# A change to a kernel

A Trainium2 kernel in raw Bass. Each change is traced through the code before it is run; then its result is given, and at the end why.

## The inputs

From the reference program:

~~~python
D_MODEL = 1024
BATCH = 1
SEQ = 512
DEPTH = 1
CHUNK = 64
EPS = 1e-6
RWKV_HEAD = 64
RWKV_HEADS = 8
RWKV_WIDTH = RWKV_HEADS * RWKV_HEAD
DECAY_LORA = 64
ICLR_LORA = 64
GATE_LORA = 128
GN_EPS = 64e-5
MLSTM_HEADS = 4
MLSTM_DK = 64
MLSTM_DV = 128
MLSTM_QK = MLSTM_HEADS * MLSTM_DK
MLSTM_WIDTH = MLSTM_HEADS * MLSTM_DV
CONV_WIDTH = 4
GATE_SOFTCAP = 15.0
MIX_WIDTH = RWKV_WIDTH + MLSTM_WIDTH
RWKV_COLS = 3 * RWKV_WIDTH + DECAY_LORA + ICLR_LORA + GATE_LORA
MLSTM_COLS = 2 * MLSTM_QK + 2 * MLSTM_WIDTH + 2 * MLSTM_HEADS
IN_COLS = RWKV_COLS + MLSTM_COLS
N_GROUPS = 4
EXPERTS_PER_GROUP = 8
N_EXPERTS = N_GROUPS * EXPERTS_PER_GROUP
TOP_K = 2
D_EXPERT = 256
D_CONV = D_MODEL
CONV_WIDTH_2 = 31
SSM_EXPAND = 2
D_INNER = SSM_EXPAND * D_MODEL
HEAD_DIM = 64
N_SSM_HEADS = D_INNER // HEAD_DIM
D_STATE = 128
SSM_CONV_WIDTH = 4
D_XBC = D_INNER + 2 * N_GROUPS * D_STATE
D_FF = ((8 * D_MODEL // 3 + 255) // 256) * 256
NORM_EPS = 1e-6
LN_EPS = 1e-5
def setup_inputs(seed=0):
    out = dict(first_inputs(seed))
    for name, value in second_inputs(seed + 1).items():
        if name != "x":
            out[name + "_2"] = value
    return out
def setup_inputs(seed=0):
    import zlib
    import numpy as np
    out = dict(_drawn_inputs(seed))
    spreads = {}
    factors = {'ada_b': 4.462,
     'mix_norm_w': 7.935,
     'rwkv_w_up': 22.04,
     'rwkv_k_k': 200.0,
     'rwkv_k_a': 4.494,
     'rwkv_gn_w': 64.0,
     'rwkv_gn_b': 200.0,
     'mlstm_conv_b': 200.0,
     'mlstm_i_b': 64.0,
     'mlstm_hn_w': 64.0,
     'ffn_norm_w': 31.816,
     'moe_b_group': 64.0,
     'moe_b_router': 64.0,
     'b_ada_mix_2': 5.571,
     'conv_dw_b_2': 8.0,
     'conv_ln_w_2': 3.976,
     'conv_ln_b_2': 35.732,
     'ssm_conv_b_2': 8.0,
     'd_skip_2': 8.0,
     'ssm_norm_w_2': 3.068,
     'b_ada_ffn_2': 4.781,
     'rwkv_w0': 8.0,
     'mlstm_conv_w': 8.0,
     'mlstm_f_b': 8.0}
    for name, (base, spread) in spreads.items():
        noise = np.random.default_rng([zlib.crc32(name.encode()), seed]).standard_normal(out[name].shape)
        drawn = base * np.exp(spread * noise) if base else spread * noise
        out[name] = __import__('jax').numpy.asarray(drawn.astype(out[name].dtype))
    for name, factor in factors.items():
        out[name] = (out[name] * factor).astype(out[name].dtype)
    return out
~~~

## The kernel

This version passes the check below. Parts that the changes do not touch are left out, as marked.

~~~python
from contextlib import ExitStack
import numpy as np
import concourse.bass as bass
from concourse import mybir
ALU = mybir.AluOpType
ACT = mybir.ActivationFunctionType
F32 = mybir.dt.float32
F32R = mybir.dt.float32r
AX = mybir.AxisListType
P = 128
T = 512
D = 1024
KD = D // P
TT = T // P
RING = 6
MORE = 18
UNIT = 8 * P
PAD = 4
TP = T + PAD
RW = 4
R_TILES = 14
M_TILES = 12
# ... lines 23 to 29 left out
MOE_FIRST = 34
# ... lines 31 to 70 left out
MOD_LATE = 40
MOD_OUT = 64
MOD_RING = 4
FIRST = 6
SH_M, SC_M, G_M, SH_F, SC_F, G_F = (8 * i for i in range(6))
# ... lines 76 to 216 left out
class Steps:
    def __init__(self, engine, semaphore):
        self.engine, self.semaphore, self.count = engine, semaphore, 0
    def mark(self, instruction):
        instruction.then_inc(self.semaphore, 1)
        self.count += 1
    def wait(self):
        self.engine.wait_ge(self.semaphore, self.count)
def two_block_program(nc, x_d, w_d, mod_w_d, c_d, col_d, con_d, sma_d, lora_d, combine_d, h_d, y_d, table_d, x_kept_d, out_d):
    with ExitStack() as ctx:
        signals = {}
        def S(name):
            while name in GOES_ON:
                name = GOES_ON[name][0]
            if name not in signals:
                signals[name] = ctx.enter_context(nc.semaphore(name))
            return signals[name]
        def at_count(name, n):
            semaphore = S(name)
            while name in GOES_ON:
                name, before = GOES_ON[name]
                n = n + before
            return semaphore, n
# ... lines 240 to 243 left out
        def halves(name, over, offset, *shape):
            return nc.alloc_sbuf_tensor_at(name, [P, *shape], F32R, offset=base[over] + 4 * offset)
        ring = sb("ring", [P, RING, UNIT])
        xT = sb("xT", [P, KD, T])
# ... lines 248 to 251 left out
        mod = sb("mod", [P, 96])
        late = sb("late", [P, 3, D])
# ... lines 254 to 261 left out
        arena = sb("arena", [P, AW])
        bank = [ctx.enter_context(nc.psum_tensor(f"bank{b}", [P, T], F32)) for b in range(8)]
        def area(offset, *shape):
            n = int(np.prod(shape))
            assert offset + n <= AW, (offset, n)
            v = arena[:, offset:offset + n]
            if len(shape) == 2:
                v = v.rearrange("p (a b) -> p a b", a=shape[0])
            if len(shape) == 3:
                v = v.rearrange("p (a b c) -> p a b c", a=shape[0], b=shape[1])
            return v
# ... lines 273 to 276 left out
        def row_to_all(row, rows, lo=0):
# ... lines 278 to 286 left out
        silu_c = late[:, 0, :]
        LATE_SLOTS = [(0, late[:, 1, :], 128), (1, late[:, 2, :], 256), ("_a", arena[:, 0:D], 0), ("_b", arena[:, D:2 * D], 0)]
        OUT_SLOTS = [(0, late[:, 1, :], 224), (1, late[:, 2, :], 352), ("_out", arena[:, 8192:8192 + D], 0)]
        lora_up, g_up = late[:, 1, 0:512], late[:, 1, 512:D]
        router_b = sma[:, SMA["router_b"]:SMA["router_b"] + 36]
        hi_ring_1 = [halves("hi_ring_1a", "arena", 23656, UNIT), halves("hi_ring_1b", "arena", 27752, UNIT)]
        hi_ring_2 = halves("hi_ring_2", "arena", AW - 2 * UNIT, 2, UNIT)
        SPLIT_1 = M_TILES + R_TILES + KD
        IN_UNITS = 14 * NG
        MIX_UNITS = IN_UNITS + 2 * KD
        MIX_FIRST = MOE_FIRST + MOE_UNITS
# ... lines 298 to 307 stand in the diff
                return hi_ring_2[:, u % 2, :]
            return hi_ffn[(u - FFN_FIRST) % 3]
        first_w = area(6192, FIRST, UNIT)
        first_lo_r = halves("first_lo", "arena", 6192, FIRST, UNIT)
        first_hi_r = halves("first_hi", "arena", 13416, FIRST, UNIT)
        early_ones = area(6192 + FIRST * UNIT, P)
        def mod_column(i):
            return i if i >= MOD_EARLY else (SC_M if i % 2 == 0 else SH_M) + i // 2
        in_h_hi_r = halves("in_h_hi", "xT", 0, KD, T)
        gates_lo_r = halves("gates_lo", "sma", SMA["gates"], 8, 8)
        gates_hi_r = ctx.enter_context(nc.sbuf_tensor("gates_hi", [P, 8, 8], F32R))
        ring_r = halves("lo_ring", "ring", 0, RING, UNIT)
# ... lines 320 to 339 left out
        def x_in(t, lo=0, n=T):
            return r_proj[:, t, PAD + lo:PAD + lo + n]
        at = {}
# ... lines 343 to 349 left out
        def m_rows(row, lo=0, n=T):
# ... lines 351 to 441 left out
        def act_q_k(act):
            for t in range(4):
                act.wait_ge(*at_count("m_conv", 16 + t - 3))
                act.activation(q_k[:, t, :], q_k[:, t, :], ACT.Silu, bias=column("mlstm_conv_b", t)).then_inc(S("q_k"), 1)
# ... lines 446 to 489 left out
        def dve_gate_rows(dve, steps):
# ... lines 491 to 507 left out
            dve.tensor_tensor(by_tile(m_rows(w_row)), by_tile(m_rows(max_row)), carried, ALU.subtract).then_inc(S("m_logs"), 1)
            dve.tensor_tensor(by_tile(m_rows(k_row)), by_tile(m_rows(g_row)), last_b, ALU.subtract).then_inc(S("m_logs"), 1)
            dve.tensor_tensor(m_small[0:MH, 8:8 + TT], m_last, m_small[0:MH, 4:4 + TT], ALU.subtract).then_inc(S("m_logs"), 1)
            dve.tensor_tensor(m_rows(f_row), m_rows(b_row), m_rows(max_row), ALU.subtract).then_inc(S("m_logs"), 1)
# ... lines 512 to 515 left out
        def dve_gate_cols(dve):
# ... lines 517 to 524 left out
            for h in range(MH):
                dve.wait_ge(*at_count("max_done", h + 1))
                for tt in range(TT):
                    dve.tensor_scalar(decay[:, tt, h * P:h * P + P], bank[at[("max", h)]][:, tt * P:tt * P + P],
                                      m_cols[:, tt * MH + h:tt * MH + h + 1], 0.0, ALU.subtract, ALU.max).then_inc(S("decay_arg"), 1)
# ... lines 530 to 594 left out
        sa = area(V0 + RW * T, 2, 512)
        u_tok = area(0, TT, 512)
# ... lines 597 to 603 stand in the diff
        prod = ring_words[:, 8 * 512:8 * 768].rearrange("p (q n) -> p q n", q=8)
        r_state = rstd[:, 1, 0:256].rearrange("p (n i) -> p n i", n=RW)
# ... lines 606 to 613 left out
        def n_prod(l, k, x):
# ... lines 615 to 621 stand in the diff
                mm(out[:, :], lora_up[0:64, n * P:n * P + P], r_proj[0:64, WA_TILE, PAD:TP]).then_inc(S("lora_done"), 1)
            for n in range(RW):
                out = take(("a_up", n), ("r_a", n + 1))
                mm(out[:, :], lora_up[64:128, n * P:n * P + P], r_proj[64:128, WA_TILE, PAD:TP]).then_inc(S("lora_done"), 1)
            for n in range(RW):
                out = take(("g_up", n), ("gate_r", n + 1))
                mm(out[:, :], g_up[:, n * P:n * P + P], r_proj[:, G_TILE, PAD:TP]).then_inc(S("lora_done"), 1)
# ... lines 629 to 707 left out
            pe.wait_ge(*at_count("unit_done", M_TILES + R_TILES))
# ... lines 709 to 768 left out
            for c in range(2 * TT):
# ... lines 770 to 787 left out
                pe.wait_ge(*at_count("sa", 2 * c + 2))
                pe.wait_ge(*at_count("y_state_done", c + 1))
                if c < 7:
                    for n in range(RW):
                        for par in range(2):
                            h = 2 * n + par
                            last = mm(new[c][64 * par:64 * par + 64, n * 64:n * 64 + 64], b_tok[rows, tt, h * 64:h * 64 + 64],
                                      sa[rows, tt % 2, h * 64:h * 64 + 64], False, True)
                    last.then_inc(S("new_state_done"), 1)
                for n in range(RW):
                    for par in range(2):
                        h, q = 2 * n + par, 2 * tt + par
                        mm(y[64 * par:64 * par + 64, n * 64:n * 64 + 64], sa[rows, tt % 2, h * 64:h * 64 + 64], r_b[rows, q, n * 64:n * 64 + 64], False, False)
# ... lines 801 to 804 left out
                last.then_inc(S("y_in_done"), 1)
                if c >= 2 and half == 0:
# ... lines 807 to 815 stand in the diff
            act.wait_ge(*at_count("y_mlstm", MH))
            for n in range(RW):
                act.wait_ge(*at_count("lora_done", n + 1))
                act.activation(rate[:, n, :], bank[at[("decay_up", n)]][:, :], ACT.Sigmoid, bias=column("rwkv_w0", n)).then_inc(S("rate"), 1)
            for n in range(RW):
                act.wait_ge(*at_count("lora_done", RW + n + 1))
                act.activation(b_in[:, n, :], bank[at[("a_up", n)]][:, :], ACT.Sigmoid, bias=column("rwkv_a0", n)).then_inc(S("r_a"), 1)
            for n in range(RW):
                act.wait_ge(*at_count("lora_done", 2 * RW + n + 1))
# ... lines 825 to 841 left out
            def product(l, k):
                for x, q in enumerate(chains(k)):
                    act.wait_ge(*at_count("ox_done", n_prod(l, k, x)))
                    if l > 1:
                        act.wait_ge(*at_count("xox_done", n_level(l - 1, k, x)))
# ... lines 847 to 852 stand in the diff
                    act.activation(ab[:, q, 256:512], bank[at[("bv", q)]][:, 0:256], ACT.Copy).then_inc(S("bv"), 1)
            product(1, 0)
            for s in range(20):
# ... lines 856 to 860 left out
                    act.activation(bonus[:, n, :], bonus[:, n, :], ACT.Identity, bias=column("rwkv_gn_b", n)).then_inc(S("bonus_b"), 1)
                if s >= 8:
                    turned((s - 8) // 4 + 1, s % 4)
            for k in range(4):
                for x, q in enumerate(chains(k)):
                    act.wait_ge(*at_count("u_done", 2 * k + x + 1))
                    act.activation(u_tok[:, q // 2, :].rearrange("p (n two d) -> p n two d", n=4, two=2)[:, :, q % 2, :],
                                   four(bank[at[("u", q)]][:, 0:256]), ACT.Copy).then_inc(S("u"), 1)
# ... lines 869 to 886 left out
            def upper(tt):
                act.wait_ge(*(at_count("y_rwkv", tt + 1) if tt < TT - 1 else at_count("y_last", 1)))
                act.activation(y_hi_r[:, 0:RW, tt * P:tt * P + P], y_rwkv[:, :, tt * P:tt * P + P], ACT.Copy).then_inc(S("y_hi"), 1)
            for n in range(MH):
                act.activation(y_hi_r[:, RW + n, :], y_mlstm[:, n, :], ACT.Copy).then_inc(S("y_hi"), 1)
# ... lines 892 to 900 stand in the diff
                    rate_out(c // 2 - 1)
                if c >= 4 and c % 2 == 0:
                    upper(c // 2 - 2)
# ... lines 904 to 910 stand in the diff
                dve.wait_ge(*at_count("shifted", t))
            else:
                dve.wait_ge(*at_count("pads", 2))
# ... lines 914 to 920 stand in the diff
            steps.mark(dve.tensor_scalar(gain[:, 0:4], col[:, COL["rwkv_k_a"]:COL["rwkv_k_a"] + 4], -1.0, 1.0, ALU.mult, ALU.add))
# ... lines 922 to 947 left out
            for n in range(RW):
                dve.tensor_tensor(rate[:, n, :], sums[:, n, :], rate[:, n, :], ALU.subtract).then_inc(S("rate_before"), 1)
# ... lines 950 to 973 left out
            dve.wait_ge(*at_count("unit_done", M_TILES + R_TILES))
# ... lines 975 to 977 left out
            for k in range(4):
                for x, q in enumerate(chains(k)):
# ... lines 980 to 985 stand in the diff
                for x, q in enumerate(chains(k)):
                    dve.wait_ge(*at_count("xox_done", n_level(l, k, x)))
                    dve.wait_ge(*at_count("inv", n_level(l - 1, k, x)))
                    dve.tensor_tensor(inv2[:, q, 0:n], inv2[:, q, 0:n], bank[at[("xx", l, q)]][:, 0:n], ALU.subtract).then_inc(S("inv"), 1)
# ... lines 990 to 995 stand in the diff
                    y = y_rwkv[:, n, tt * P:tt * P + P]
# ... lines 997 to 1004 left out
            for c in range(2 * TT):
                tt, half = divmod(c, 2)
                rows = slice(64 * half, 64 * half + 64)
                dve.wait_ge(*at_count("ws_done", c + 1))
                if tt >= 2 and half == 0:
                    dve.wait_ge(*at_count("y_in_done", 2 * tt - 2))
                for par in range(2):
                    by_par = lambda x: x.rearrange("p (n two d) -> p n two d", n=4, two=2)[:, :, par, :]
                    dve.scalar_tensor_tensor(by_par(sa[rows, tt % 2, :]), four(bank[at[("ws", c, par)]][rows, 0:256]), -1.0, by_par(u_tok[rows, tt, :]),
                                             ALU.mult, ALU.subtract).then_inc(S("sa"), 1)
# ... lines 1015 to 1020 left out
                if c >= 2 and half == 0:
# ... lines 1022 to 1030 stand in the diff
            steps.mark(dve.tensor_tensor(y, y, bonus[:, :, tt * P:tt * P + P], ALU.add))
            steps.wait()
            dve.wait_ge(*at_count("gate_r", RW))
# ... lines 1034 to 1040 stand in the diff
                        if l == 0:
                            pool.wait_ge(*at_count("pairs", q + 1))
                        elif l == 1:
                            pool.wait_ge(*at_count("xox_done", n_level(0, k, x)))
                        else:
                            pool.wait_ge(*at_count("ox_done", n_prod(l - 1, k, x)))
                        pool.tensor_tensor(four(level_t[:, q, :]), four(ab[:, q, 0:256]),
                                           constant("levels", l, 64).rearrange("p (a t) -> p a t", a=1).broadcast_to([P, 4, 64]), ALU.mult).then_inc(S("level"), 1)
            for n in range(MH):
                pool.wait_ge(*at_count("y_hi", n + 1))
# ... lines 1051 to 1058 stand in the diff
                pool.tensor_tensor(y, y, gate_r[:, :, tt * P:tt * P + P], ALU.mult).then_inc(S("y_rwkv"), 1)
                pool.wait_ge(*at_count("y_hi", MH + tt + 1))
                pool.tensor_tensor(y_rwkv_r[:, :, tt * P:tt * P + P], y, y_hi_r[:, 0:RW, tt * P:tt * P + P].bitcast(F32), ALU.subtract).then_inc(S("y_lo"), 1)
# ... lines 1062 to 1129 left out
        def pe_dense(pe, mm, weights):
# ... lines 1131 to 1134 left out
            def pair(p, turn, odd, first=False):
# ... lines 1136 to 1139 left out
                for j in range(4):
                    w = [weights(turn, odd, 2 * j + e) for e in range(2)]
                    for kk in range(2):
                        k = 2 * j + kk
                        for e in range(2):
                            for x in range(4):
                                last = mm(bank[4 * e + x][:, :], w[e][:, kk * 512 + x * P:kk * 512 + x * P + P], hT[:, k, :], k == 0, k == KD - 1)
                            if kk:
                                last.then_inc(S("unit_done"), 1)
                w = [weights(turn, odd, 8 + i) for i in range(4)]
                pe.wait_ge(*at_count("moe_act", p * 4 + 4))
                for n in range(KD):
                    for i in range(4):
                        f, e = divmod(i, 2)
                        last = mm(bank[n][:, :], w[i][:, n * P:n * P + P], expert_act[:, e, f, :], i == 0, i == 3)
                        if n == KD - 1:
                            last.then_inc(S("unit_done"), 1)
# ... lines 1157 to 1183 left out
        def act_dense(act):
# ... lines 1185 to 1190 left out
            def silu(p):
                act.wait_ge(*at_count("unit_done", p * PAIR_UNITS + (at["moe_units"] + 8)))
                for e in range(2):
                    for f in range(2):
                        act.activation(expert_silu[:, e, f, :], bank[4 * e + f][:, :], ACT.Silu).then_inc(S("moe_silu"), 1)
# ... lines 1196 to 1198 left out
        def dve_moe(dve, steps):
# ... lines 1200 to 1216 left out
            dve.tensor_tensor(exp_g[:, :, :], gl, wide(gm, NG), ALU.subtract).then_inc(S("group_arg"), 1)
# ... lines 1218 to 1517 left out
        def pe_mix2(pe, mm, flip, take, project, project_both, norm_add, rotation):
# ... lines 1519 to 1590 left out
            def dt_rows(k):
                hi, lo = h_tiles[k]
# ... lines 1593 to 2150 left out
        def dve_norm(dve, steps, name, weight, scale, in_place=False, between=None):
# ... lines 2152 to 2176 left out
        def act_upper(act, u):
            if u < FIRST:
                act.wait_ge(*at_count(f"landed{u}", 16))
                act.activation(first_hi_r[:, u, :], first_w[:, u, :], ACT.Copy).then_inc(S("split_hi"), 1)
                return
            act.wait_ge(*at_count(f"landed{u % RING}", n_landed(u)))
            if u >= MIX_FIRST + 4 or FIRST + 2 <= u < MIX_FIRST:
                act.wait_ge(*at_count("unit_done", u - 1))
            act.activation(hi_unit(u), ring[:, u % RING, :], ACT.Copy).then_inc(S("split_hi"), 1)
        def pool_lower(pool, first, count, before):
            def lower(u, done):
                pool.wait_ge(*at_count("split_hi", done))
                pool.tensor_tensor(ring_r[:, u % RING, :], ring[:, u % RING, :], hi_unit(u).bitcast(F32), ALU.subtract).then_inc(S("split"), 1)
            start = 0
            if first == FIRST:
                for j in range(RING):
                    lower(first + j, before + j + 1)
                    if j == 2:
                        pool.wait_ge(*at_count("unit_done", FIRST))
# ... lines 2196 to 2207 left out
        def pool_split(pool, first, count, before, homes=2):
            def split(u, landed, used, done):
                pool.wait_ge(*at_count(f"landed{u % RING}", landed))
                pool.wait_ge(*at_count("unit_done", used))
                hi, w = hi_unit(u), ring[:, u % RING, :]
                pool.tensor_tensor(hi, w, column("zero").broadcast_to([P, UNIT]), ALU.add).then_inc(S("split_hi"), 1)
                pool.wait_ge(*at_count("split_hi", done))
                pool.tensor_tensor(ring_r[:, u % RING, :], w, hi.bitcast(F32), ALU.subtract).then_inc(S("split"), 1)
            with pool.Fori(0, count // RING) as i:
                for j in range(RING):
                    u = first + j
                    split(u, i * 16 + n_landed(u), i * RING + (u + 1 - homes), i * RING + (before + j + 1))
            for j in range(count // RING * RING, count):
                u = first + j
                split(u, n_landed(u), u + 1 - homes, before + j + 1)
        def split_gates(pool):
# ... lines 2224 to 2226 left out
            pool.tensor_tensor(gates_lo_r[:, :, :], gates_w, gates_hi_r[:, :, :].bitcast(F32), ALU.subtract).then_inc(S("gates_lo"), 1)
        block = ctx.enter_context(nc.Block())
        @block.tensor
        def _(pe):
            unsplit = [FIRST]
            unit = [0]
            turn = [0]
            freed = [None] * 8
            def mm(out, lhsT, rhs, start=True, stop=True):
                return pe.matmul(out, lhsT, rhs, start=start, stop=stop, skip_group_check=True)
            def flip(out, x):
                return pe.matmul(out, x, ident, start=True, stop=True, is_transpose=True, skip_group_check=True)
            rotation = [8]
            def take(key, freed_by, b=None):
                if b is None:
                    b = turn[0] % rotation[0]
                    turn[0] = (b + 1) % rotation[0]
                if freed[b] is not None:
                    pe.wait_ge(*at_count(*freed[b]))
                freed[b] = freed_by
                at[key] = b
                return bank[b]
            def project_split(key, freed_by, rhs, ready, counts, b=None):
                out = None
                n = len(rhs)
                for u in range(-(-n // 8)):
                    w_hi, w_lo = (w.rearrange("p (k n) -> p k n", k=8) for w in (
                        hi_unit(unit[0]), ring_r[:, unit[0] % RING, :]))
                    unit[0] += 1
                    pe.wait_ge(*at_count("split", unit[0] - unsplit[0]))
                    if out is None:
                        out = take(key, freed_by, b)
                    for k in range(min(8, n - 8 * u)):
                        i = 8 * u + k
                        if counts:
                            pe.wait_ge(*(at_count(ready, counts[i]) if isinstance(counts[i], int) else at_count(*counts[i])))
                        hi, lo = rhs[i]
                        mm(out[:, :], w_hi[:, k, :], hi, i == 0, False)
                        mm(out[:, :], w_lo[:, k, :], hi, False, False)
                        last = mm(out[:, :], w_hi[:, k, :], lo, False, i == n - 1)
                    last.then_inc(S("unit_done"), 1)
                at[("unit",) + key] = unit[0]
            def project_both(keys, rhs, ready, beside=None):
# ... lines 2270 to 2274 left out
                pe.wait_ge(*at_count("split", unit[0] - unsplit[0]))
                for key, freed_by, b in keys:
                    outs.append(take(key, freed_by, b))
                for k in range(KD):
# ... lines 2279 to 2281 left out
                    hi, lo = rhs[k]
                    for out, (w_hi, w_lo) in zip(outs, pairs):
# ... lines 2284 to 2286 left out
                        if k == KD - 1:
                            last.then_inc(S("unit_done"), 1)
# ... lines 2289 to 2297 left out
            def first_units():
                outs = [take(("m", u), ("m_proj", u + 1)) for u in range(FIRST)]
                for k in range(KD):
                    hi, lo = h_tiles[k]
# ... lines 2302 to 2309 left out
                    for u in range(FIRST):
                        last = mm(outs[u][:, :], first_hi_r[:, u, w], lo, False, k == KD - 1)
                        if k == KD - 1:
                            last.then_inc(S("unit_done"), 1)
# ... lines 2314 to 2324 left out
            for i in range(2):
                out = take(("gate", i), ("gate_raw", i + 1))
                for k in range(KD):
                    w_hi, w_lo = (w[:, k, 4 * i:4 * i + 4] for w in (gates_hi_r, gates_lo_r))
                    hi, lo = h_tiles[k]
# ... lines 2330 to 2337 left out
            pe_v_turn(pe, flip, take)
            r_tiles(1, 2, 3)
            pe_gate_rows(pe, mm, take)
            pe_k_turn(pe, flip, take)
# ... lines 2342 to 2346 left out
                if tt < TT - 1:
                    pe_scores(pe, mm, take, tt + 1)
# ... lines 2349 to 2358 stand in the diff
                    norm_add("norm_ffn", out, n - 1)
            norm_add("norm_ffn", out, KD - 1)
            pe_moe(pe, mm, flip, take, unit, freed)
            norm_sum("norm_out", ("norm_out_std", 1))
            norm_sum("norm_mix2", ("norm_mix2_std", 1))
            at["first_split"] = unit[0]
            unsplit[0] = unit[0] - (SPLIT_1 - FIRST)
            rotation[0] = 6
            pe_mix2(pe, mm, flip, take, project_split, project_both, norm_add, rotation)
            pe_ffn2(pe, mm, take, project_split, project_both, norm_add)
            at["splits"] = unit[0] - at["first_split"]
        @block.sync
        def _(sp):
            def load_mod(i):
                if i < MOD_ARENA:
                    slot, into = i % MOD_RING, mod_ring[:, i % MOD_RING, :]
                    if i >= MOD_RING:
                        sp.wait_ge(*at_count("mod_used", i - MOD_RING + 1))
                elif i < MOD_LATE:
                    slot, into = 1, late[:, 2, :]
                    sp.wait_ge(*at_count("mod_used", i))
                elif i < MOD_OUT:
                    slot, into, _ = LATE_SLOTS[(i - MOD_LATE) % 4]
                    sp.wait_ge(*at_count("mod_used", max(MOD_LATE, i - 3)))
                else:
                    slot, into, _ = OUT_SLOTS[(i - MOD_OUT) % 3]
                    if i >= MOD_OUT + 3:
                        sp.wait_ge(*at_count("mod_used", i - 2))
                sp.dma_start(into, mod_w_d[mod_column(i)]).then_inc(S(f"mod_landed{slot}"), 16)
            def load_unit(u):
                if u >= 2 * RING:
                    sp.wait_ge(*at_count("unit_done", u - RING + 1))
                into = first_w[:, u, :] if u < FIRST else ring[:, u % RING, :]
                sp.dma_start(into, w_d[u]).then_inc(S(f"landed{u % RING}"), 16)
            x_flat = xT[:, :, :].rearrange("p a b -> p (a b)")
            sp.dma_start(silu_c, c_d[0:1, :].broadcast_to([P, D])).then_inc(S("c_landed"), 16)
# ... lines 2395 to 2407 left out
            sp.dma_start(late[:, 1, :], lora_d).then_inc(S("smalls_landed"), 16)
            for i in range(MOD_EARLY, MOD_EARLY + MOD_RING):
                load_mod(i)
            in_units = M_TILES + R_TILES
            for i in range(MOD_EARLY + MOD_RING, MOD_ARENA):
                if i % 2 == 0:
                    load_unit(2 * RING + (i - MOD_EARLY - MOD_RING) // 2)
                load_mod(i)
            for u in range(3 * RING, in_units):
                load_unit(u)
                if u == 3 * RING:
                    load_mod(MOD_ARENA)
                if u >= 22:
# ... lines 2421 to 2445 stand in the diff
            for y in range(RING, 2 * PAIR_UNITS):
                if y == RING:
                    sp.wait_ge(*at_count("unit_done", MOE_FIRST))
                sp.dma_start(moe_slot(y), w_d[MOE_FIRST + y]).then_inc(S(f"moe_w{y // 2}"), 16)
            with sp.Fori(1, PAIRS // 2) as i:
                for y in range(2 * PAIR_UNITS):
                    if y % 2 == 0:
                        sp.wait_ge(*at_count("unit_done", i * (2 * PAIR_UNITS) + (MOE_FIRST - 2 * PAIR_UNITS + y + 2)))
                    sp.dma_start(moe_slot(y), w_d[i * (2 * PAIR_UNITS) + (MOE_FIRST + y)]).then_inc(S(f"moe_w{y // 2}"), 16)
            def load_late(u):
                sp.wait_ge(*at_count("unit_done", u - RING + 1))
                sp.dma_start(ring[:, u % RING, :], w_d[u]).then_inc(S(f"landed{u % RING}"), 16)
# ... lines 2458 to 2462 left out
            for u in range(start, start + RING):
                sp.wait_ge(*at_count("unit_done", u - 2 * PAIR_UNITS + 1))
                sp.dma_start(ring[:, u % RING, :], w_d[u]).then_inc(S(f"landed{u % RING}"), 16)
            with sp.Fori(0, (IN_UNITS - RING) // RING) as i:
                for j in range(RING):
                    u = start + RING + j
                    sp.wait_ge(*at_count("unit_done", i * RING + (u - RING + 1)))
                    sp.dma_start(ring[:, u % RING, :], w_d[i * RING + u]).then_inc(S(f"landed{u % RING}"), 16)
            for u in range(start + IN_UNITS // RING * RING, out_units):
                load_late(u)
            for u in range(54):
                load_late(out_units + u)
                if u == 19:
                    sp.wait_ge(*at_count("group_sum_done", NG))
                    sp.dma_start(silu_c, c_d[1:2, :].broadcast_to([P, D])).then_inc(S("c_3_landed"), 16)
# ... lines 2478 to 2485 left out
            with sp.Fori(out_units // RING + 9, rounds) as i:
                for u in range(RING):
                    sp.wait_ge(*at_count("unit_done", (i - 1) * RING + u + 1))
                    sp.dma_start(ring[:, u, :], w_d[i * RING + u]).then_inc(S(f"landed{u}"), 16)
            for u in range(total % RING):
                sp.wait_ge(*at_count("unit_done", (rounds - 1) * RING + u + 1))
                sp.dma_start(ring[:, u, :], w_d[rounds * RING + u]).then_inc(S(f"landed{u}"), 16)
# ... lines 2493 to 2497 left out
        def _(act):
            steps = Steps(act, S("scalar_step"))
            act.wait_ge(*at_count("c_landed", 16))
            act.activation(silu_c, silu_c, ACT.Silu).then_inc(S("silu_c"), 1)
            for k in range(KD):
                act.wait_ge(*at_count("x_landed" if k < 4 else "x_landed_b", 16))
# ... lines 2504 to 2511 left out
            in_units = M_TILES + R_TILES
# ... lines 2513 to 2515 left out
            for t in range(M_TILES):
                if t >= FIRST:
                    act_upper(act, t + 2)
                act.wait_ge(*at_count("unit_done", at[("unit", "m", t)]))
# ... lines 2520 to 2522 left out
            def r_tile(t):
                if M_TILES + t + 2 < in_units:
                    act_upper(act, M_TILES + t + 2)
                act.wait_ge(*at_count("unit_done", at[("unit", "r", t)]))
# ... lines 2527 to 2541 left out
            r_tile(10)
# ... lines 2543 to 2550 stand in the diff
            act_shift(act, "norm_ffn", SH_F)
# ... lines 2552 to 2556 left out
            for u in range(MIX_FIRST, MIX_FIRST + 4):
                act_upper(act, u)
            for k in range(KD):
                act.wait_ge(*at_count("norm_out_h", k + 1))
                act.dma_start(x_kept_d[:, k * T:k * T + T], xT[:, k, :]).then_inc(S("x_kept"), 16)
# ... lines 2562 to 2577 left out
        def _(dve):
            steps = Steps(dve, S("vector_step"))
            def modulate(lo, hi):
                for i in range(lo, hi):
                    if i < MOD_ARENA:
                        slot, landed, w = i % MOD_RING, 16 * (i // MOD_RING + 1), mod_ring[:, i % MOD_RING, :]
                    elif i < MOD_LATE:
                        slot, landed, w = 1, 16 * (MOD_ARENA // MOD_RING + i - MOD_ARENA + 1), late[:, 2, :]
                    elif i < MOD_OUT:
                        slot, w, before = LATE_SLOTS[(i - MOD_LATE) % 4]
                        landed = before + 16 * ((i - MOD_LATE) // 4 + 1)
                    else:
                        slot, w, before = OUT_SLOTS[(i - MOD_OUT) % 3]
                        landed = before + 16 * ((i - MOD_OUT) // 3 + 1)
                    dve.wait_ge(*at_count(f"mod_landed{slot}", landed))
                    if i in (0, 48, MOD_OUT):
                        dve.wait_ge(*at_count("silu_c", 1 + (0, 48, MOD_OUT).index(i)))
                    dve.scalar_tensor_tensor(w, w, 1.0, silu_c2 if 48 <= i < MOD_OUT else silu_c, ALU.mult, ALU.mult, accum_out=mod[:, mod_column(i):mod_column(i) + 1]).then_inc(S("mod_used"), 1)
            def mod_bias(lo, hi):
                dve.wait_ge(*at_count("mod_used", hi))
                dve.tensor_tensor(mod[:, lo:hi], mod[:, lo:hi], col[:, COL["ada_b"] + lo:COL["ada_b"] + hi], ALU.add).then_inc(S("mod"), 1)
            def early_gain(k):
                dve.wait_ge(*at_count("mod_used", 2 * k + 2))
# ... lines 2601 to 2605 left out
            for u in range(FIRST):
                dve.wait_ge(*at_count("split_hi", u + 1))
                dve.tensor_tensor(first_lo_r[:, u, :], first_w[:, u, :], first_hi_r[:, u, :].bitcast(F32), ALU.subtract).then_inc(S("split_first"), 1)
# ... lines 2609 to 2613 left out
            for k in range(KD):
                steps.wait()
                dve.scalar_tensor_tensor(hT[:, k, :], xT[:, k, :], gain[:, k:k + 1], rstd[:, 1, :], ALU.mult, ALU.mult).then_inc(S("norm_mix_scaled"), 1)
# ... lines 2617 to 2621 left out
            dve.engine_nop().then_inc(S("mod"), 1)
# ... lines 2623 to 2637 left out
            for tt in range(TT):
# ... lines 2639 to 2643 left out
                if tt:
                    modulate(MOD_ARENA + tt, MOD_ARENA + tt + 1)
            dve_shift(dve, 9)
            modulate(36, 37)
            dve_shift(dve, 10)
            modulate(37, 38)
            dve_heads_out(dve, steps)
            for t in range(11, R_TILES):
                dve_shift(dve, t)
# ... lines 2653 to 2667 stand in the diff
            dve.wait_ge(*at_count("x_moe", KD))
# ... lines 2669 to 2671 left out
            dve_mix2(dve, steps, modulate, mod_bias)
# ... lines 2673 to 2678 left out
        def _(pool):
# ... lines 2680 to 2688 stand in the diff
            pool.wait_ge(*at_count("dt_hi", 1))
            pool.tensor_tensor(dt_lo_r[:, :, :], dt_w, dt_hi_r[:, :, :].bitcast(F32), ALU.subtract).then_inc(S("dt_lo"), 1)
            pool_lower(pool, at["first_split"], MIX_UNITS, SPLIT_1)
            pool_split(pool, MIX_FIRST + MIX_UNITS, 4 * KD, SPLIT_1 + MIX_UNITS)
            pool.wait_ge(*at_count("mod_used", MODS))
            pool_split(pool, FFN_FIRST, at["splits"] - (FFN_FIRST - MIX_FIRST), SPLIT_1 + FFN_FIRST - MIX_FIRST, 3)
def _units(w, columns=None):
    w = w if columns is None else w[:, columns]
    k, n = w.shape
    kt = k // P
    units = -(-kt // 8)
    t = w.reshape(kt, P, n // P, P).transpose(2, 1, 0, 3)
    if kt % 8:
        t = np.concatenate([t, np.zeros((n // P, P, units * 8 - kt, P), w.dtype)], axis=2)
    return t.reshape(n // P, P, units, UNIT).transpose(0, 2, 1, 3).reshape(-1, P, UNIT)
def weight_stream(a):
# ... lines 2705 to 2711 stand in the diff
                   for e in (2 * p, 2 * p + 1)]
        parts += [np.stack(gate_up, axis=1).reshape(8, P, UNIT)]
        parts += [down[2 * p:2 * p + 2].transpose(1, 0, 2, 3).reshape(4, P, D)]
    x0, z0 = 4096, 2048
    for g in range(NG):
        parts += [_units(w2, slice(1024 * h + 128 * (2 * g + i), 1024 * h + 128 * (2 * g + i) + 128))
                  for i in range(2) for h in range(2)]
        parts += [_units(w2, slice(z0 + 512 * g, z0 + 512 * g + 512)),
                  _units(w2, slice(x0 + 2048 + 128 * g, x0 + 2048 + 128 * g + 128)),
                  _units(w2, slice(x0 + 2560 + 128 * g, x0 + 2560 + 128 * g + 128)),
                  _units(w2, slice(x0 + 512 * g, x0 + 512 * g + 512))]
# ... lines 2723 to 2821 left out
~~~

## The check

Each version is built for the chip and then run in the instruction-level simulator with its race detector on. The run must end, and the outputs must be finite and agree with the reference within bounds. A version can fail by a data race, a semaphore race, a deadlock, NaN or inf, wrong values, a read of memory that it has not written, or a refusal by the build. The simulator fills memory that was never written with NaN and refuses most reads of bytes that still belong to an earlier tile. The race detector takes semaphore waits and drains, with what follows from them, as order. Queue order serves between TensorE's matmuls and transposes, except in the row-tile case below; on another engine it does not order a compute instruction's write after an earlier compute instruction's read, whatever the distance. It also counts as data races, when nothing orders them, two engines on one PSUM bank and 32-partition quadrant, reads included; two matmuls from different row tiles of one tiling mode into one bank and quadrant; and two Pool instructions in which different Q7 cores both read or both write the same 16 partitions, the cores being counted from each operand's start partition. A wait on an engine's compute instruction covers its earlier compute instructions. Most reads of SBUF or PSUM bytes last written under another tensor's name are refused, padding included.

## Change 1, to the kernel above

~~~diff
--- before.py
+++ after.py
@@ -298,10 +298,14 @@
         FFN_FIRST = MIX_FIRST + MIX_UNITS + 4 * KD
         hi_start_2 = halves("hi_start_2", "arena", 22616, 2, UNIT)
         hi_late = halves("hi_late", "late", D, UNIT)
+        hi_out = [hi_late, halves("hi_late_2", "late", 2 * D, UNIT)]
+        OUT_FIRST = M_TILES + R_TILES
         hi_ffn = [hi_late[:, :], hi_ring_2[:, FFN_FIRST % 2, :], hi_ring_2[:, 1 - FFN_FIRST % 2, :]]
         def hi_unit(u):
+            if u < OUT_FIRST:
+                return hi_ring_1[u % 2][:, :]
             if u < SPLIT_1:
-                return hi_ring_1[u % 2][:, :]
+                return hi_out[u % 2][:, :]
             if u < MIX_FIRST + 2:
                 return hi_start_2[:, u - MIX_FIRST, :]
             if u < FFN_FIRST:
@@ -597,7 +601,7 @@
         r_b, r_k = area(25704, 2 * TT, 256), area(27752, 2 * TT, 256)
         level_t = area(4128, 2 * TT, 256)
         gn_square, gn_rate = area(4128, RW, P), area(4640, RW, P)
-        silu_c2 = area(5152, D)
+        silu_c2 = area(12384, D)
         ab = xT
         ring_words = ring[:, :, :].rearrange("p a b -> p (a b)")
         inv2 = ring_words[:, 0:8 * 512].rearrange("p (q n) -> p q n", q=8)
@@ -615,7 +619,7 @@
             return 8 * (l - 1) + 2 * k + x + 1
         def four(x):
             return x.rearrange("p (h t) -> p h t", h=4)
-        def pe_rwkv(pe, mm, flip, take):
+        def pe_rwkv(pe, mm, flip, take, out_half):
             pe.wait_ge(*at_count("r_lora", 2))
             for n in range(RW):
                 out = take(("decay_up", n), ("rate", n + 1))
@@ -807,9 +811,14 @@
                     group_mean(tt - 1)
                 if c >= 3 and half == 1:
                     group_var(tt - 1)
+                if c >= 3:
+                    out_half(0, c - 3)
             group_mean(TT - 1)
+            out_half(0, 5)
             group_var(TT - 1)
-        def act_rwkv(act, steps):
+            out_half(0, 6)
+            out_half(0, 7)
+        def act_rwkv(act, steps, upper_out):
             act.wait_ge(*at_count("shifted", R_TILES))
             act.activation(r_proj[0:64, WA_TILE, PAD:TP], r_proj[0:64, WA_TILE, PAD:TP], ACT.Tanh).then_inc(S("r_lora"), 1)
             act.activation(x_in(G_TILE), x_in(G_TILE), ACT.Sigmoid).then_inc(S("r_lora"), 1)
@@ -847,6 +856,8 @@
                     act.activation(prod[:, q, :], bank[at[("ox", l, q)]][:, 0:256], ACT.Copy).then_inc(S("prod"), 1)
             for tt in range(TT):
                 turned(0, tt)
+            act.wait_ge(*at_count("c_2_landed", 16))
+            act.activation(silu_c2, silu_c2, ACT.Silu).then_inc(S("silu_c"), 1)
             for k in range(4):
                 for x, q in enumerate(chains(k)):
                     act.wait_ge(*at_count("bv_done", 2 * k + x + 1))
@@ -892,9 +903,12 @@
             for c in range(2 * TT):
                 act.wait_ge(*at_count("y_in_done", c + 1))
                 act.activation(y_rwkv[:, :, c * C64:c * C64 + C64], four(bank[at[("y", c)]][:, 0:256]), ACT.Copy).then_inc(S("y_raw"), 1)
-                if c == 0:
-                    act.wait_ge(*at_count("c_2_landed", 16))
-                    act.activation(silu_c2, silu_c2, ACT.Silu).then_inc(S("silu_c"), 1)
+                if c < 2:
+                    upper_out(c)
+                if c == 5:
+                    upper_out(2)
+                if c == 7:
+                    upper_out(3)
                 if c >= 2 and c % 2 == 0:
                     square(c // 2 - 1)
                 if c >= 3 and c % 2:
@@ -904,7 +918,9 @@
             square(TT - 1)
             rate_out(TT - 1)
             upper(TT - 2)
+            upper_out(4)
             upper(TT - 1)
+            upper_out(5)
         def dve_shift(dve, t):
             dve.wait_ge(*at_count("r_proj", t + 1))
             if t:
@@ -914,7 +930,7 @@
             dve.tensor_tensor(shift_diff, x_in(t, -1), x_in(t), ALU.subtract).then_inc(S("shift_diff"), 1)
             dve.wait_ge(*at_count("shift_diff", t + 1))
             dve.scalar_tensor_tensor(x_in(t), shift_diff, column("rwkv_mu", t), x_in(t), ALU.mult, ALU.add).then_inc(S("shifted"), 1)
-        def dve_rwkv(dve, steps):
+        def dve_rwkv(dve, steps, modulate, mod_bias, half_add):
             dve.wait_ge(*at_count("shifted", R_TILES))
             for n in range(RW):
                 dve.tensor_scalar(kk[:, n, :], x_in(4 + n), column("rwkv_k_k", n), None, ALU.mult).then_inc(S("kk_raw"), 1)
@@ -980,6 +996,7 @@
                     dve.wait_ge(*at_count("xox_done", n_level(0, k, x)))
                     dve.tensor_tensor(inv2[:, q, :].rearrange("p (h t) -> p h t", h=8), eye,
                                       bank[at[("xx", 0, q)]][:, :].rearrange("p (h t) -> p h t", h=8), ALU.subtract).then_inc(S("inv"), 1)
+                modulate(MOD_LATE + k, MOD_LATE + k + 1)
             for s in range(20):
                 l, k = 1 + s // 4, s % 4
                 n = 256 if l == 5 else 512
@@ -990,6 +1007,8 @@
                 if s in (0, 2, 4, 6):
                     for q in (s, s + 1):
                         masked("rp", q, [r_b[:, q, :], r_k[:, q, :]], "causal64")
+                modulate(MOD_LATE + 4 + s, MOD_LATE + 5 + s)
+            mod_bias(MOD_LATE, MOD_OUT)
             def scaled(tt):
                 dve.wait_ge(*at_count("gn_std", tt + 1))
                 for n in range(RW):
@@ -1022,9 +1041,13 @@
                     centred(tt - 1)
                 if c >= 3 and half == 1:
                     scaled(tt - 1)
+                if c >= 4:
+                    half_add(0, c - 4)
             tt = TT - 1
             y = y_rwkv[:, :, tt * P:tt * P + P]
             centred(tt)
+            half_add(0, 4)
+            half_add(0, 5)
             scaled(tt)
             dve.wait_ge(*at_count("gn_scaled", TT))
             dve.wait_ge(*at_count("bonus_b", RW))
@@ -1034,7 +1057,7 @@
             dve.tensor_tensor(y, y, gate_r[:, :, tt * P:tt * P + P], ALU.mult).then_inc(S("y_last"), 1)
             dve.wait_ge(*at_count("y_hi", MH + TT))
             dve.tensor_tensor(y_rwkv_r[:, :, tt * P:tt * P + P], y, y_hi_r[:, 0:RW, tt * P:tt * P + P].bitcast(F32), ALU.subtract).then_inc(S("y_last"), 1)
-        def pool_rwkv(pool, steps):
+        def pool_rwkv(pool, steps, lower_out):
             for l in range(6):
                 for k in range(4):
                     for x, q in enumerate(chains(k)):
@@ -1051,8 +1074,12 @@
                 pool.tensor_tensor(y_mlstm_r[:, n, :], y_mlstm[:, n, :], y_hi_r[:, RW + n, :].bitcast(F32), ALU.subtract).then_inc(S("y_lo"), 1)
             pool.wait_ge(*at_count("bonus_b", RW))
             pool.wait_ge(*at_count("gate_r", RW))
+            lower_out(0)
+            lower_out(1)
             for tt in range(TT - 1):
                 y = y_rwkv[:, :, tt * P:tt * P + P]
+                if tt:
+                    lower_out(1 + tt)
                 pool.wait_ge(*at_count("gn_scaled", tt + 1))
                 steps.mark(pool.tensor_tensor(y, y, bonus[:, :, tt * P:tt * P + P], ALU.add))
                 steps.wait()
@@ -2349,10 +2376,31 @@
             r_tiles(9, 10)
             pe_head_sums(pe, mm, take)
             r_tiles(11, 12, 13)
-            pe_rwkv(pe, mm, flip, take)
             y_tiles = [(y_hi_r[:, RW + n, :], y_mlstm_r[:, n, :]) for n in range(MH)] + [(y_hi_r[:, n, :], y_rwkv_r[:, n, :]) for n in range(RW)]
+            def out_half(part, n):
+                j, odd = divmod(n, 2)
+                w_hi, w_lo = (w.rearrange("p (n k m) -> p n k m", n=2, k=4)[:, odd, :, :] for w in (
+                    hi_unit(unit[0]), ring_r[:, unit[0] % RING, :]))
+                if not odd:
+                    pe.wait_ge(*at_count("split", unit[0] + 1 - unsplit[0]))
+                out = take(("w_out", part, n), ("x_mix" if part else "x_half", n + 1))
+                for k in range(4):
+                    if n == 0:
+                        for count in ([(("y_lo", k + 1),)], [(("y_lo", 7), ("y_last", 2))])[part][0]:
+                            pe.wait_ge(*at_count(*count))
+                    hi, lo = y_tiles[4 * part + k]
+                    mm(out[:, :], w_hi[:, k, :], hi, k == 0, False)
+                    mm(out[:, :], w_lo[:, k, :], hi, False, False)
+                    last = mm(out[:, :], w_hi[:, k, :], lo, False, k == 3)
+                if odd:
+                    last.then_inc(S("unit_done"), 1)
+                    unit[0] += 1
+                else:
+                    last.then_inc(S("w_half"), 1)
+                at[("unit", "w_out", part, n)] = unit[0]
+            pe_rwkv(pe, mm, flip, take, out_half)
             for n in range(KD):
-                project_split(("w_out", n), ("x_mix", n + 1), y_tiles, "y_lo", [1, 2, 3, 4, ("y_last", 2), 7, 7, 7] if n == 0 else None)
+                out_half(1, n)
                 if n == 0:
                     out = take(("norm_ffn", "sum"), ("norm_ffn_std", 1))
                 else:
@@ -2421,25 +2469,17 @@
                     load_mod(MOD_ARENA + u - 21)
             for i in range(MOD_ARENA + 5, MOD_LATE):
                 load_mod(i)
+            sp.wait_ge(*at_count("lora_done", 3 * RW))
+            sp.dma_start(silu_c2, c_d[1:2, :].broadcast_to([P, D])).then_inc(S("c_2_landed"), 16)
+            for i in range(MOD_LATE, MOD_OUT):
+                load_mod(i)
             sp.wait_ge(*at_count("u", 2 * TT))
             sp.wait_ge(*at_count("w_t", 4))
             for u in range(in_units, in_units + 2):
                 load_unit(u)
-            sp.dma_start(silu_c2, c_d[1:2, :].broadcast_to([P, D])).then_inc(S("c_2_landed"), 16)
             sp.dma_start(x_flat, x_d).then_inc(S("x_landed"), 16)
-            for u in range(in_units + 2, in_units + RING):
+            for u in range(in_units + 2, MOE_FIRST):
                 load_unit(u)
-            for i in range(MOD_LATE, MOD_LATE + 2):
-                load_mod(i)
-            sp.wait_ge(*at_count("sa", 4 * TT))
-            for i in range(MOD_LATE + 2, MOD_LATE + 4):
-                load_mod(i)
-            for u in range(in_units + RING, MOE_FIRST):
-                load_unit(u)
-                for i in range(3):
-                    load_mod(MOD_LATE + 4 + 3 * (u - in_units - RING) + i)
-            for i in range(MOD_LATE + 10, MOD_OUT):
-                load_mod(i)
             for y in range(RING):
                 sp.wait_ge(*at_count("unit_done", MOE_FIRST + y - RING + 1))
                 sp.dma_start(moe_slot(y), w_d[MOE_FIRST + y]).then_inc(S(f"moe_w{y // 2}"), 16)
@@ -2543,8 +2583,14 @@
             act_head_gains(act, steps)
             for t in range(11, R_TILES):
                 r_tile(t)
-            act_rwkv(act, steps)
+            def upper_out(j):
+                if j == 0:
+                    act.wait_ge(*at_count("mod_used", MOD_OUT))
+                act_upper(act, OUT_FIRST + j)
+            act_rwkv(act, steps, upper_out)
             for k in range(KD):
+                if k in (2, 4):
+                    upper_out(5 + k // 2)
                 act.wait_ge(*at_count("x_mix", k + 1))
                 act_square(act, "norm_ffn", k)
             act_std(act, "norm_ffn")
@@ -2653,15 +2699,23 @@
                 if t < 13:
                     modulate(27 + t, 28 + t)
             mod_bias(MOD_ARENA, MOD_LATE)
-            dve_rwkv(dve, steps)
-            dve.wait_ge(*at_count("mod", 2))
-            dve.wait_ge(*at_count("x_landed", 32))
+            def half_add(part, n):
+                if part == 0 and n == 0:
+                    dve.wait_ge(*at_count("mod", 2))
+                    dve.wait_ge(*at_count("x_landed", 32))
+                if n % 2 == 0:
+                    dve.wait_ge(*at_count("w_half", 4 * part + n // 2 + 1))
+                else:
+                    dve.wait_ge(*at_count("unit_done", at[("unit", "w_out", part, n)]))
+                if part:
+                    dve.wait_ge(*at_count("x_half", n + 1))
+                dve.scalar_tensor_tensor(xT[:, n, :], bank[at[("w_out", part, n)]][:, :], mod[:, G_M + n:G_M + n + 1], xT[:, n, :],
+                                         ALU.mult, ALU.add).then_inc(S("x_mix" if part else "x_half"), 1)
+            dve_rwkv(dve, steps, modulate, mod_bias, half_add)
+            half_add(0, 6)
+            half_add(0, 7)
             for n in range(KD):
-                dve.wait_ge(*at_count("unit_done", at[("unit", "w_out", n)]))
-                dve.scalar_tensor_tensor(xT[:, n, :], bank[at[("w_out", n)]][:, :], mod[:, G_M + n:G_M + n + 1], xT[:, n, :],
-                                         ALU.mult, ALU.add).then_inc(S("x_mix"), 1)
-                modulate(MOD_LATE + 3 * n, MOD_LATE + 3 * n + 3)
-            mod_bias(MOD_LATE, MOD_OUT)
+                half_add(1, n)
             dve.wait_ge(*at_count("mod", 4))
             dve_norm(dve, steps, "norm_ffn", "ffn_norm_w", SC_F)
             dve_moe(dve, steps)
@@ -2680,9 +2734,13 @@
             pool.memset(m_proj[:, :, 0:PAD], 0.0).then_inc(S("pads"), 1)
             pool.memset(early_ones, 1.0).then_inc(S("ones"), 1)
             pool_lower(pool, FIRST, M_TILES + R_TILES - FIRST, FIRST)
-            pool_rwkv(pool, Steps(pool, S("pool_step")))
-            pool.wait_ge(*at_count("y_in_done", 2 * TT))
-            pool_split(pool, M_TILES + R_TILES, KD, M_TILES + R_TILES)
+            def lower_out(j):
+                u = OUT_FIRST + j
+                pool.wait_ge(*at_count("split_hi", u + 1))
+                pool.tensor_tensor(ring_r[:, u % RING, :], ring[:, u % RING, :], hi_unit(u).bitcast(F32), ALU.subtract).then_inc(S("split"), 1)
+            pool_rwkv(pool, Steps(pool, S("pool_step")), lower_out)
+            for j in range(KD // 2, KD):
+                lower_out(j)
             pool_moe(pool)
             pool.wait_ge(*at_count("smalls_landed", 32))
             pool.tensor_tensor(dt_hi_r[:, :, :], dt_w, column("zero").rearrange("p (a b) -> p a b", a=1).broadcast_to([P, KD, 32]), ALU.add).then_inc(S("dt_hi"), 1)
@@ -2705,7 +2763,8 @@
     w_in, w2 = a["w_in"][0], a["w_in_2"][0]
     parts = [_units(w_in, slice(1792, 1792 + 1536)), _units(w_in, slice(0, 1792))]
     w_out = a["w_out"][0]
-    parts += [_units(np.concatenate([w_out[512:], w_out[:512]]))]
+    halves = _units(np.concatenate([w_out[512:], w_out[:512]])).reshape(4, 2, P, 2, 512)
+    parts += [halves.transpose(3, 0, 2, 1, 4).reshape(KD, P, UNIT)]
     down = a["moe_w_down"][0].reshape(NE, 2, P, D)
     for p in range(PAIRS):
         gate_up = [np.concatenate([a["moe_w_gate"][0, e], a["moe_w_up"][0, e]], axis=1).reshape(4, 2, P, 512).transpose(0, 2, 1, 3).reshape(4, P, UNIT)
~~~

### Trace

1. The diff, hunk by hunk.
 - `hi_out`, `OUT_FIRST` = 26: upper halves of units 26..33 move from `hi_ring_1` to `late` rows 1 and 2.
 - `silu_c2` moves from arena 5152 to 12384 (1024 words).
 - `pe_rwkv` takes `out_half`; half projections follow steps c = 3..7.
 - `act_rwkv`: the second silu goes before the `bv` copies; `upper_out` calls are spread over the y loop.
 - `dve_rwkv`: `modulate` of tiles 40..63 goes into the inverse loops, then `mod_bias`; `half_add` goes into the c loop.
 - `pool_rwkv`: `lower_out` calls.
 - PE: `out_half` with semaphores `w_half`, `x_half`, `x_mix`, `unit_done`.
 - SP: loads of `c_2` and tiles 40..63 move ahead of the waits on `u` and `w_t`; units 26..33 follow.
 - ACT, DVE and Pool main programs: the helpers, with `mod_used`, `split_hi`, `split`.
 - Host: the `w_out` units are repacked into half-K pairs.

2. `hi_out`. The uppers go to `late[:, 1]` and `late[:, 2]`, which are also LATE_SLOTS 0 and 1. `upper_out(0)` has `act.wait_ge(*at_count("mod_used", MOD_OUT))`, so all 64 modulations precede the first upper. The LoRA matrices in `late[:, 1]` are read by the 12 `lora_done` matmuls, and SP waits `lora_done` 3*RW = 12 before loading tile 40. Both orders close.

3. Reuse of the two uppers. u = 28 takes `hi_out[0]` again and `act_upper` waits `unit_done` 27, the end of unit 26. Units end at odd n: `out_half(0, 1)` runs at c = 4, and `upper_out(2)` comes at c = 5. `upper_out(3)` at c = 7 needs unit 27, ended by `out_half(0, 3)` at c = 6. `upper_out(4)` needs 29, ended by `out_half(0, 5)` after `group_mean(3)`. `upper_out(5)` needs 30, ended by `out_half(0, 7)`. The counts close, and no cycle shows in these waits.

4. Ring and halves. Unit 26 goes to ring slot 2, and the loads follow SP's waits `u` 8 and `w_t` 4. u = 32 waits `unit_done` 27, so slot 2 is reloaded after unit 26. `split` is waited at `unit[0] + 1 - unsplit[0]`: for unit 26 that is 21, the 20 lowers of units 6..25 plus one. The count agrees.

5. `half_add` counts. For even n the wait is `w_half` 4*part + n//2 + 1, that is 1..4 for part 0 and 5..8 for part 1; `w_half` is raised once per even n. For odd n, `unit_done` at the recorded unit is used. Part 1 waits `x_half` n+1 before the second in-place add. This closes.

6. Host layout. Each `_units` result, a [P, 8*128] unit per column tile, is reshaped (4, 2, P, 2, 512) and transposed to (part, j, P, odd, 512). PE views a unit as n=2, k=4, m=128, so `odd` selects the column tile and k runs over that part's four rows. Part 0 is `w_out[512:]`, the mLSTM half, matched by `y_tiles[0:4]`. The mapping agrees.

7. The moved modulations. LATE_SLOTS holds four buffers: `late[:, 1, :]`, `late[:, 2, :]`, `arena[:, 0:D]` and `arena[:, D:2 * D]`. Tile i uses slot (i - 40) % 4. By hand: i = 40 takes `late[:, 1]`; 41 takes `late[:, 2]`; 42 takes arena 0..1023; 43 takes arena 1024..2047. Near the end, i = 60 and 61 use `late`, 62 uses arena 0..1023 and 63 (23 % 4 = 3) uses arena 1024..2047. SP waits `mod_used` i - 3, so tile 63 loads after 60 uses, the last of which is tile 59 in the same slot. DMA against the previous modulate closes.

8. Who else owns arena 0..2047 at that time? `u_tok = area(0, TT, 512)` is exactly arena words 0..2047, four blocks of 512. In the old order SP loaded tiles 42 and 43 only after `sa` reached 4*TT = 16, the last use of `u_tok` in the state loop. In the new order the modulations are to finish before `u_tok` is born. What makes ACT wait for them?

9. ACT's writer of `u_tok` is
 `act.wait_ge(*at_count("u_done", 2 * k + x + 1))`
 `act.activation(u_tok[:, q // 2, :]..., ACT.Copy).then_inc(S("u"), 1)`.
 The only wait printed with it is on PE's `u_done`. The `mod_used` wait of 64 is in `upper_out(0)`, issued in the y loop, after all eight `u_tok` copies. The silu of `silu_c2` comes earlier and waits only `c_2_landed`.

10. Can `u_done` carry the order through PE? PE's lines there are left out. The inverse that u needs comes from DVE's `inv`. In DVE's loop, pass s subtracts with `.then_inc(S("inv"), 1)` and then issues `modulate(MOD_LATE + 4 + s, MOD_LATE + 5 + s)`. At s = 19 the last two `inv` increments come first; modulate(63, 64) follows, with no later `inv`. A PE wait on the largest `inv` value therefore covers tile 62 (s = 18) but not tile 63. PE waiting per chain would leave 62 open as well.

11. Could a later DVE event stand in front of u? After the s loop the printed DVE code has `mod_bias`, then the definitions for normalisation, then the c loop, whose first act is `ws_done`, and whose `sa` reads `u_tok`. That is downstream of u. The diff adds no wait on `mod_used` to PE or to ACT before these copies, and older lines had no reason for one, since tiles 40..63 then came after the state loop.

12. The collision in bytes. modulate(63) is `dve.scalar_tensor_tensor(w, w, 1.0, silu_c2 ...)` with w = arena 1024..2047, a read and a write in place. ACT's copies for chains with q // 2 = 2 and 3 write arena 1024..1535 and 1536..2047. ACT and DVE are independent engines, and the Trainium skill's overview says they synchronise only through semaphores. DVE's instruction waits `mod_landed_b` and, for earlier tiles, `silu_c`; neither orders it against `u`. If ACT goes first, its copy is also unordered with the DMA of tile 63, which waits only `mod_used` 60. So both directions lack an edge.

13. Remaining place: `silu_c2` at arena 12384. SP writes it after `lora_done` 12 and ACT applies silu before DVE's tile 48 (s = 4) waits `silu_c` 2. Some earlier owners of those words are in left-out lines, so nothing is concluded. The step from silu to modulate is ordered.

14. Deadlock check on the moved loads: SP's `mod_used` waits are fed by DVE in the inverse loops, and DVE's landings come from SP before its wait on `u`. No cycle appears.

15. Ranking. The clearest fault is the pair in step 12: tile 63's in-place modulate, and its DMA, against ACT's `u_tok` copies, with the last `inv` increment issued before that modulate. A detector that works by order reports it however the engines happen to be timed. The waits for halves, uppers and units close, so no deadlock or wrong count stands before it. The residual doubt is PE's left-out wait lines before u. The forecast is a data race in arena 1024..2047.

Verdict before the run: it fails with a data race (chance of passing: 14 in 100).

### Result

The version failed with a data race.

~~~text
RaceCondition: Single-core race (core 0)
WRITE(arena) without proper synchronization with prior op WRITE(arena) which is DVE instruction #361, but this WRITE is only synchronized with DVE instructions through #357.
Prior Instruction I-13105 : DVE TensorScalarPtr wait:S[pads]>=98 out=[dt.float32@arena_set:[[29920, 128], [1, 1024]], dt.float32@mod_set+62:[[96, 128], [1, 1]]] in=[dt.float32@arena_set:[[29920, 128], [1, 1024]], 1, dt.float32@arena_set+12384:[[29920, 128], [1, 1024]]] op0=AluOpType.mult reverse0=False op1=AluOpType.mult reverse1=False apply_transpose=False is_tensor_scalar_addr=False is_scalar_tensor_tensor=True is_tensor_tensor_scan=False negate_second_output=False  update:S[mod_used]++1
Current Instruction I-10989 : ACT Activation wait:S[u_done]>=1 out=[dt.float32@arena_set:[[29920, 128], [128, 4], [1, 64]]] in=[dt.float32@bank7_set:[[512, 128], [1, 256]], 0, 1, 0] func=ActivationFunctionType.Copy  update:S[u]++1
~~~

## Trying a fix

Steps 10 and 12 found this fault. DVE #361 writes `mod_set+62` and arena 0..1023, so it is tile 62; ACT's `u_done` >= 1 copy into `u_tok` is ordered only through #357. A single ACT wait for `mod_used` `MOD_OUT` before the copies covers tiles 62 and 63.

~~~diff
--- before.py
+++ after.py
@@ -873,4 +873,5 @@
                 if s >= 8:
                     turned((s - 8) // 4 + 1, s % 4)
+            act.wait_ge(*at_count("mod_used", MOD_OUT))
             for k in range(4):
                 for x, q in enumerate(chains(k)):
~~~

All eight copies now follow the 64th modulation, and each modulation follows its own DMA, so both edges close. The modulations need SP loads, the earlier silu and products that ACT issues before this wait, so a deadlock is unlikely, though PE's left-out order matters. The larger risk is a hidden fault in the y loop: a bank taken by `out_half`, or a later owner of arena 12384..13407. Chance of passing: 70 in 100.

The patched version passed the check.

The run confirms that this wait closes the reported pair and that nothing behind it fails; the patched version was not run on a chip. The patch cures the fault and keeps all the moved work. It gives up the overlap of the copies into arena 0..1023 with `modulate(63, 64)`, since those need only count 63. Issuing each pass's `modulate` before its `inv` subtractions is not shown to be enough: the first copy was ordered only through DVE #357, and tiles 62 and 63 would still follow the `inv` increments of the earlier passes. The try says that steps 10 and 12 found this fault, but step 12 named tile 63, and only step 10 left tile 62 open. The deadlock estimate was partly a guess at PE's left-out lines.

## Why change 1 failed

The rule is the Trainium skill overview's: the engines run in parallel and synchronise only through semaphores. The message reports that this order is missing between DVE's write of tile 62 and ACT's first copy into `u_tok`. Before the change, SP waited `sa` 4*TT = 16 before loading tiles 42 and 43, and the modulations followed `dve_rwkv`, so `u_tok` had been used by then. The result on a chip can be harmed: a late modulate overwrites u in place. This was not run on a chip.

The trace in hindsight. Steps 8 to 10 decided it: `u_tok` shares arena 0..2047 with two modulation slots, and `inv` comes before the modulate in each pass. Step 15 missed the reported place in "The forecast is a data race in arena 1024..2047": the reported pair lies in words 0..1023. That does not refute the pair of tile 63, since the printed lines leave it without an edge too. Step 10 had left this open with "PE waiting per chain would leave 62 open as well"; the result settles that it was open. Tile 63 and its DMA, named in step 12, were not reported; in the patched version both are ordered before the copies. Steps 10 and 13 met left-out lines and said so.

To carry over. When a load-and-use loop moves earlier past another phase, check who owns each slot's bytes in the new place, and find a wait that covers the last use, not only the last increment issued just before it.
